# A change to a kernel

A Trainium2 kernel in raw Bass. Each change is traced through the code before it is run; then its result is given, and at the end why.

## The inputs

From the reference program:

~~~python
D_MODEL = 1024
BATCH = 1
SEQ = 256
DEPTH = 1
GDN_HEADS = 4
GDN_HEAD_DIM = 128
MLSTM_HEADS = 4
MLSTM_HEAD_DIM = 128
GDN_W = GDN_HEADS * GDN_HEAD_DIM
MLSTM_W = MLSTM_HEADS * MLSTM_HEAD_DIM
CONV_WIDTH = 4
GDN_CHUNK = 64
MLSTM_CHUNK = 64
PROJ_SIZES = (3 * GDN_W, GDN_W, GDN_HEADS, GDN_HEADS,
              2 * MLSTM_W, MLSTM_W, MLSTM_W, MLSTM_HEADS, MLSTM_HEADS)
PROJ_DIM = sum(PROJ_SIZES)
MEM_TOKENS = 256
XA_HEADS = 4
XA_HEAD_DIM = D_MODEL // XA_HEADS
PEER_HEADS = 8
PEER_N_KEYS = 128
PEER_N_EXPERTS = PEER_N_KEYS * PEER_N_KEYS
PEER_TOPK = 16
PEER_HALF = 128
PEER_QUERY_DIM = 2 * PEER_HALF
PEER_BLOCK = 128
NORM_EPS = 1e-6
DEPTH_2 = 2
N_A_LAYERS = DEPTH_2 // 2
N_B_LAYERS = DEPTH_2 - N_A_LAYERS
DN_ALPHA = (2.0 * DEPTH_2) ** 0.25
DN_BETA = (8.0 * DEPTH_2) ** -0.25
LN_EPS = 1e-5
FFN_DIM = int(math.ceil(8 * D_MODEL / 3 / 256)) * 256
SGU_HIDDEN = 4 * D_MODEL
SGU_HALF = SGU_HIDDEN // 2
SGU_GROUPS = 8
SGU_GROUP_DIM = SGU_HALF // SGU_GROUPS
def setup_inputs(seed=0):
    out = dict(first_inputs(seed))
    for name, value in second_inputs(seed + 1).items():
        if name != "x":
            out[name + "_2"] = value
    return out
def setup_inputs(seed=0):
    import zlib
    import numpy as np
    out = dict(_drawn_inputs(seed))
    spreads = {}
    factors = {'norm_mix_w': 5.847,
     'gdn_norm_w': 8.0,
     'mlstm_i_bias': 23.307,
     'mlstm_norm_w': 54.413,
     'norm_xa_w': 8.0,
     'norm_mem_w': 8.0,
     'norm_ffn_w': 64.0,
     'norm_final_w': 24.575,
     'rel_table_2': 3.962,
     'sgu_ln_g_2': 8.0,
     'sgu_ln_b_2': 51.489,
     'sgu_b_s_2': 4.709,
     'cmp_b1_2': 24.497}
    for name, (base, spread) in spreads.items():
        noise = np.random.default_rng([zlib.crc32(name.encode()), seed]).standard_normal(out[name].shape)
        drawn = base * np.exp(spread * noise) if base else spread * noise
        out[name] = jnp.asarray(drawn.astype(out[name].dtype))
    for name, factor in factors.items():
        out[name] = (out[name] * factor).astype(out[name].dtype)
    return out
~~~

## The kernel

This version passes the check below. Parts that the changes do not touch are left out, as marked.

~~~python
from contextlib import ExitStack, contextmanager
import numpy as np
import concourse.bass as bass
from concourse import mybir
F32 = mybir.dt.float32
U32 = mybir.dt.uint32
F32R = mybir.dt.float32r
ALU = mybir.AluOpType
ACT = mybir.ActivationFunctionType
AX_X = mybir.AxisListType.X
P = 128
D = 1024
# ... lines 13 to 17 left out
RING = 3
# ... lines 19 to 22 left out
HEADS = 4
# ... lines 24 to 28 left out
PEER_HEADS = 8
# ... lines 30 to 36 left out
NH = 16
KVG = 4
HDIM = 64
CMP_LEN = 32
NCOLS = 116
CMP_STRIDE = 16
NCMP = SEQ // CMP_STRIDE - CMP_LEN // CMP_STRIDE + 1
# ... lines 44 to 81 left out
class Signals:
    def __init__(self, nc, ctx, size):
        self.pools = [[ctx.enter_context(nc.semaphore(f"stage_{'even' if n == 0 else 'odd'}_{m}"))
# ... lines 85 to 87 left out
    def new(self):
        self.taken += 1
        return self.pools[self.stage % 2][self.taken - 1]
# ... lines 91 to 97 left out
class Weights:
# ... lines 99 to 128 left out
    def issue(self, sp, end):
        end = min(end, self.count)
        while self.issued < end:
# ... lines 132 to 136 left out
            last = min(start + units * per, end)
# ... lines 138 to 161 left out
        self.before = k.before
# ... lines 163 to 166 left out
    def high(self, act, n, i=0, per=0):
# ... lines 168 to 195 left out
    def finished(self, engine, n, i=0, per=0):
# ... lines 197 to 222 left out
        self.splits_eaten, self.highed, self.written, self.banks_read = splits_eaten, highed, written, banks_read
# ... lines 224 to 294 left out
    return act.activation(dst, src, ACT.Copy, scale=scale)
# ... lines 296 to 304 left out
        self.before = None
        self.gains_free = None
        self.sig = Signals(nc, ctx, 68)
# ... lines 308 to 324 left out
        self.psum = ctx.enter_context(nc.psum_tensor("banks", [P, 8, 512], F32))
# ... lines 326 to 342 left out
            def _(pool):
                self.sig.clear_other(pool)
# ... lines 345 to 360 left out
        def _(pool):
            self.sig.clear_other(pool)
def use_slot(pe, k, g, turn=None):
    pe.wait_ge(k.w.loaded[g % RING], 16 * ((g // RING if turn is None else turn) + 1))
def used_slot(engine, k, g, turn=None):
# ... lines 366 to 381 left out
        self.high, self.written = (k.sig.new() for _ in range(2))
def begin_program(k, begun, gain, bias, padded):
    a, block = k.a, k.open
    consts = a["constants"].rearrange("p (c n) -> p c n", n=P)
    @block.sync
    def _(sp):
        for i in range(TILES):
            sp.dma_start(k.x[:, i, :], a["x"][0][i * P:(i + 1) * P, :]).then_inc(begun.x_landed[i], 16)
        sp.dma_start(gain, a["norm_mix_w"].partition_broadcast(P).rearrange("p a d -> p (a d)")).then_inc(begun.gain_landed, 16)
        k.w.issue(sp, RING)
        sp.dma_start(k.cols[:, :], a["parameter_columns"]).then_inc(begun.cols_landed, 16)
        sp.dma_start(k.ones[:, :], consts[:, C_ONES, :]).then_inc(begun.ones_landed, 16)
    @block.scalar
    def _(act):
        act.dma_start(k.ident[:, :], consts[:, C_IDENT, :]).then_inc(begun.ident_landed, 16)
    @block.vector
    def _(dve):
        dve.memset(k.eps[:, 0:1], EPS).then_inc(k.boot, 1)
        dve.memset(k.eps[:, 1:2], LN_EPS).then_inc(k.boot, 1)
        dve.memset(padded[:, :, 0:3], 0.0).then_inc(begun.zeroed, 1)
        dve.memset(bias.table[32:33, :], NEG).then_inc(begun.zeroed, 1)
COL_MIX, COL_XA, COL_MEM, COL_FFN, COL_CONV, COL_B1 = 0, 8, 16, 24, 32, 112
def turn_chunks(pe, k, src, tile, ready, first=0, normed=None, own=range(8)):
# ... lines 405 to 412 left out
    for _ in range(n):
        pe.matmul(k.psum[:, 1, 0:P], k.ident[:, :], k.ones[:, :], start=True, stop=True)
def first_norm(k, ctx, begun, xn, gain):
    block = k.open
    stat = k.sb(ctx, "row_stats", [P, 3, TILES])
    warm = k.sb(ctx, "unused_root", [P, 1])
    squared, rooted, recip, normed, banks = (k.sig.new() for _ in range(5))
# ... lines 420 to 422 left out
    def _(act):
        act.wait_ge(k.boot, 2)
        act.activation(warm[:, :], k.eps[:, 0:1], ACT.Sqrt)
        for i in range(TILES):
            act.wait_ge(begun.x_landed[i], 16)
            act.activation(xn[:, i, :], k.x[:, i, :], ACT.Square, accum_out=stat[:, 0, i:i + 1]).then_inc(squared, 1)
            act.wait_ge(squared, i + 1)
            act.activation(stat[:, 1, i:i + 1], stat[:, 0, i:i + 1], ACT.Sqrt, bias=k.eps[:, 0:1], scale=1.0 / D
                           ).then_inc(rooted, 1)
        highs(act, 0, 2)
        begin.highs(act)
        highs(act, 2, 4)
# ... lines 435 to 450 left out
    def _(pe):
        pe.wait_ge(begun.ident_landed, 16)
        for i in range(TILES):
            turn_chunks(pe, k, xn[:, i, :], i, banks, 4, normed)
# ... lines 455 to 497 left out
        def _(sp):
            if along:
                along.load(sp)
            k.stream(sp)
# ... lines 502 to 593 left out
        def _(sp):
            if load:
                load_gains(k, sp, load[0], loaded, load[1])
            k.stream(sp)
            if load:
                sp.wait_ge(loaded, 32)
        @block.tensor
        def _(pe):
            for m in range(slots):
                split.ready(pe, m)
                wh, wl = split.rows(m)
                for r in range(2):
                    ins = down(pe, k, aT.at(slice(0, P), 2 * m + r), (wh[:, r, :], wl[:, r, :]), m == 0 and r == 0,
                               m == slots - 1 and r == 1)
                ins.then_inc(split.eaten, 1)
        take_act, take_dve = finish(ctx, block, lambda engine: split.finished(engine, slots - 1))
        @block.scalar
        def _(act):
            for m in range(slots):
                split.high(act, m)
            take_act(act)
        @block.vector
        def _(dve):
            for m in range(slots):
                split.low(dve, m)
            take_dve(dve)
# ... lines 620 to 622 left out
        own = slice(i * P, (i + 1) * P)
# ... lines 624 to 641 left out
def copy_to(k, dst):
    def finish(ctx, block, done):
        copied = k.sig.new()
# ... lines 645 to 655 left out
def project_and_normalise(k, s, begun, bias, padded, memT):
    g0 = k.w.take(MIXER_PANELS)
    with ExitStack() as ctx, k.stage() as block:
# ... lines 659 to 667 left out
        weighed = root[:, :, :].rearrange("p a n -> p (a n)").rearrange("p (b c n) -> p b c n", b=4, c=4)
# ... lines 669 to 672 left out
        tapped, shaped, squared, sums, rooted, inverted, normed, scaled, gates_landed, expd, logs, cums, turned, copied, gstep = \
# ... lines 674 to 680 left out
        def _(sp):
            sp.dma_start(mem, k.a["mem"][0].rearrange("(i p) d -> p i d", p=P)).then_inc(mem_landed, 16)
            for n, name in enumerate(("gdn_dt_bias", "gdn_a_log", "mlstm_i_bias", "mlstm_f_bias")):
                sp.dma_start(row[:, n, :], k.a[name].partition_broadcast(P).rearrange("p a h -> p (a h)")
                             ).then_inc(gates_landed, 16)
            k.w.issue(sp, 2 * RING)
            sp.dma_start(s.consts[:, :, :], k.a["constants"].rearrange("p (c n) -> p c n", n=P)).then_inc(k.masks_landed, 16)
            sp.dma_start(bias.table[0:32, :], k.a["rel_table_2"]).then_inc(k.table_landed, 16)
            sp.dma_start(bias.onehot[:, :], k.a["bucket_onehot"]).then_inc(k.table_landed, 16)
            k.stream(sp)
# ... lines 691 to 770 left out
        def _(act):
# ... lines 772 to 779 left out
            def copy_turned(n, bank, at):
                act.wait_ge(turned, n + 1)
                act.activation(s.natural[:, at:at + 4, :], bank4(k, bank), ACT.Copy).then_inc(copied, 1)
# ... lines 783 to 793 left out
            for m in range(MIXER_PANELS):
                if m + BUFFERS < MIXER_PANELS:
                    split.high(act, m + BUFFERS)
                if m == 9:
                    act.wait_ge(narrow_done, 1)
                    act.activation(s.gates[:, :, :], k.psum[:, 4, 0:TILES * 16].rearrange("p (i n) -> p i n", i=TILES),
                                   ACT.Copy).then_inc(narrow_read, 1)
                take(m)
                if m == 4:
                    for b in range(4):
                        act.wait_ge(mem_weighed, b + 1)
                        split_high(act, memT.hi[bank_part(b)], weighed[:, b, :, :]).then_inc(mem_high, 1)
# ... lines 806 to 828 left out
        def _(pool):
            pool.wait_ge(mem_low, 4)
            for n in range(2):
                pool.wait_ge(shaped, 2 * n + 2)
                part = s.conv[:, 4 * n:4 * n + 4, :]
                pool.tensor_tensor(sq[:, 4 * n:4 * n + 4, :], part, part, ALU.mult).then_inc(squared, 1)
            pool.wait_ge(shaped, CONVOLVED)
            pool.tensor_scalar(s.conv[:, 16:20, :], s.conv[:, 16:20, :], HD ** -0.5, None, ALU.mult).then_inc(scaled, 1)
        @block.vector
        def _(dve):
# ... lines 839 to 889 left out
            for m in range(MIXER_PANELS):
# ... lines 891 to 905 left out
                if m == 5:
                    for b in range(4):
                        dve.wait_ge(mem_high, b + 1)
                        split_low(dve, memT.lo[bank_part(b)], weighed[:, b, :, :], memT.hi[bank_part(b)]).then_inc(mem_low, 1)
# ... lines 910 to 918 left out
            for kind in range(2):
                for what in range(2):
                    src = k.psum[:, 6, 16 * what:16 * what + 16].rearrange("p (i t h) -> p t h i", i=TILES, t=2)
                    dve.tensor_copy(s.run[:, kind, what, :].rearrange("p (h i) -> p h i", h=HEADS),
                                    src[:, kind, :, :]).then_inc(copied, 1)
                for half in range(2):
                    src = k.psum[:, 6, 32 + 16 * half:48 + 16 * half].rearrange("p (i t h) -> p t h i", i=TILES, t=2)
                    dst = s.total[:, kind, :].rearrange("p (h i f) -> p h i f", h=HEADS, f=2)
                    dve.tensor_copy(dst[:, :, :, half], src[:, kind, :, :]).then_inc(copied, 1)
def gdn_prepare(k, s, bias):
    gc = s.run[:, 0, 0, :]
    with ExitStack() as ctx, k.stage() as block:
        def mats(name):
            return k.sb(ctx, name, [P, PAIRS, P])
        diag, low, up, rowexp, A, Y, W, X = (mats(n) for n in
            ("gc_diagonal", "decay_low", "decay_up", "row_exp", "A", "AtW", "inv_T", "inv"))
        B = [mats(f"A_level_{b}") for b in range(2)]
        vb, kbg = mats("v_beta"), mats("k_beta_exp")
        col = k.sb(ctx, "gdn_columns", [P, 4, PAIRS])
        vs, ps, acts, pools, picked, multiplied, squared, Ys, updated = (k.sig.new() for _ in range(9))
# ... lines 939 to 948 left out
        def _(sp):
            k.stream(sp)
# ... lines 951 to 994 left out
        def _(act):
            act.activation(col[:, 1, :], gc, ACT.Exp).then_inc(acts, 1)
            act.wait_ge(vs, 3)
            act.activation(col[:, 2, :], col[:, 3, :], ACT.Exp).then_inc(acts, 1)
            act.wait_ge(vs, 5)
            act.activation(low[:, :, :], low[:, :, :], ACT.Exp).then_inc(acts, 1)
            act.wait_ge(vs, 6)
            act.activation(up[:, :, :], up[:, :, :], ACT.Exp).then_inc(acts, 1)
            act.activation(rowexp[:, :, :], both(0), ACT.Exp).then_inc(acts, 1)
            act.activation(s.glast[:, 0, :], s.total[:, 0, :], ACT.Exp).then_inc(acts, 1)
            for n in range(2, 2 * LEVELS):
                act.wait_ge(multiplied, n - 1)
                act.activation(Y[:, half(n % 2), :], part(1, n % 2), ACT.Copy).then_inc(Ys, 1)
            act.wait_ge(ps, 3)
            act.activation(s.u[:, :, :], both(0), ACT.Copy).then_inc(acts, 1)
            act.activation(s.wT[:, :, :], both(1), ACT.Copy).then_inc(acts, 1)
        @block.gpsimd
        def _(pool):
            k.sig.clear_other(pool)
            pool.dma_start(k.a["bias_rows"].rearrange("p h x -> h p x"),
                           bias.rows[:, :].unsqueeze(1).broadcast_to([NH, P, DISTS])).then_inc(k.bias_stored, 16)
            pool.wait_ge(vs, 2)
            pool.tensor_tensor(vb[:, :, :], vn, over_last(col[:, 0, :], P), ALU.mult).then_inc(pools, 1)
            pool.wait_ge(squared, 2)
            pool.wait_ge(vs, 7)
# ... lines 1020 to 1026 left out
        def _(pe):
            pe.wait_ge(vs, 1)
# ... lines 1029 to 1042 left out
            for level in range(1, LEVELS):
                steps = (2 * level, 2 * level + 1)
# ... lines 1045 to 1064 left out
def key_query_products(k, s, bias):
    with k.stage() as block:
        ps, copied, spread, bias_made = (k.sig.new() for _ in range(4))
        @block.sync
        def _(sp):
            k.stream(sp)
        @block.tensor
        def _(pe):
            for kind, (q0, k0) in enumerate(((0, 4), (12, 16))):
                for e in range(PAIRS):
                    t = slice((e % 2) * P, (e % 2 + 1) * P)
                    ins = pe.matmul(k.psum[:, 2 * kind + e // 4, (e % 4) * P:(e % 4 + 1) * P],
                                    s.conv[:, k0 + e // 2, t], s.conv[:, q0 + e // 2, t], start=True, stop=True)
                ins.then_inc(ps, 1)
            pe.wait_ge(k.table_landed, 32)
            pe.matmul(k.psum[0:NH, 4, :], bias.table[:, :], bias.onehot[:, :], start=True, stop=True).then_inc(spread, 1)
        @block.vector
        def _(dve):
            dve.wait_ge(ps, 1)
            dve.tensor_copy(s.qk_raw[:, :, :], k.psum[:, 0:2, :].rearrange("p b (a n) -> p (b a) n", n=P)).then_inc(copied, 1)
        @block.scalar
        def _(act):
            act.wait_ge(ps, 2)
            act.activation(s.mqk_raw[:, :, :], k.psum[:, 2:4, :].rearrange("p b (a n) -> p (b a) n", n=P),
                           ACT.Copy).then_inc(copied, 1)
            act.wait_ge(spread, 1)
            act.activation(bias.rows[:, :], k.psum[0:NH, 4, :], ACT.Copy).then_inc(bias_made, 1)
        k.idle_pool(block)
def memory_and_recurrences(k, s, memT):
# ... lines 1094 to 1098 left out
    with ExitStack() as ctx, k.stage() as block:
# ... lines 1100 to 1107 left out
        S = [k.sb(ctx, f"gdn_state_{n}", [P, HEADS, HD]) for n in range(2)]
# ... lines 1109 to 1111 left out
        vs, ps, acts, pools, landed, gained, panel_done, panel_read = (k.sig.new() for _ in range(8))
        ws, outs, dstate, mouts, mdstate, vns, decayed, gds, mds, rd, mrd = (k.sig.new() for _ in range(11))
# ... lines 1114 to 1119 left out
        def spread(n):
            first = (3, 5, 3)[n]
            return k.psum[:, first:first + 2, :].rearrange("p b (a n) -> p (b a) n", n=P)
        def quad(bank, p=slice(0, P)):
            return k.psum[p, bank, :].rearrange("p (h d) -> p h d", h=HEADS)
        def two(bank, p=slice(0, P)):
# ... lines 1126 to 1132 left out
        def _(sp):
            sp.dma_start(gain[:, 0:HD], k.a["gdn_norm_w"].partition_broadcast(P).rearrange("p a d -> p (a d)")).then_inc(landed, 16)
            sp.dma_start(gain[:, HD:], k.a["mlstm_norm_w"].partition_broadcast(P).rearrange("p a d -> p (a d)")).then_inc(landed, 16)
            k.stream(sp)
            sp.wait_ge(k.bias_stored, 16)
        @block.tensor
        def _(pe):
            def broadcast(n, at):
                pe.wait_ge(vs, at)
# ... lines 1142 to 1166 left out
            def delta(n):
# ... lines 1168 to 1181 left out
                ins.then_inc(outs, 1)
            def memory_cell(n):
                tile, p = place(n)
                if n == 0:
                    pe.wait_ge(vs, 33)
# ... lines 1187 to 1232 left out
        def _(dve):
# ... lines 1234 to 1248 left out
            def gdn_decay(n):
                dve.wait_ge(gds, n)
                if n >= 2:
                    dve.wait_ge(outs, n)
# ... lines 1253 to 1291 left out
            total = bl_all.rearrange("p (h n) -> p h n", h=HEADS)
# ... lines 1293 to 1371 left out
        def _(act):
            def delta_out(n):
                tile, p = place(n)
                act.wait_ge(outs, n + 1)
                act.activation(s.go[p, tile, :, :], quad(1, p), ACT.Copy).then_inc(rd, 1)
            def cell_out(n):
# ... lines 1378 to 1380 left out
                act.activation(by_bank(s.mden[p, tile, :, :]), two(3, p)[:, :, :, HD:V1], ACT.Copy).then_inc(mrd, 1)
            def copy(f):
                split.finished(act, f)
                dst = s.mem_kT[:, 2 * f:2 * f + 2, :] if f < 4 else s.mem_v[:, :, (f - 4) * COLS:(f - 3) * COLS]
                act.activation(dst, bank2(k, 7 * (f % 2)), ACT.Copy).then_inc(panel_read, 1)
# ... lines 1386 to 1390 left out
            act.wait_ge(vs, 26)
# ... lines 1392 to 1397 left out
            act.wait_ge(vs, 30)
# ... lines 1399 to 1425 left out
            act.wait_ge(vs, 33)
# ... lines 1427 to 1432 left out
        def _(pool):
            k.sig.clear_other(pool)
            pool.memset(s.v1[:, :, :, HD:HD + 1], 1.0).then_inc(pools, 1)
            pool.tensor_copy(s.v1[:, :, :, 0:HD], s.mv[:, :, :].rearrange("p i (h d) -> p i h d", h=HEADS)).then_inc(pools, 1)
            pool.wait_ge(acts, 3)
            pool.tensor_tensor(s.kw[:, :, :], s.natural[:, 16:24, :], over_last(c[:, WGT, :], P), ALU.mult).then_inc(pools, 1)
            pool.wait_ge(landed, 32)
            z = s.z[:, :, :].rearrange("p i (h d) -> p (i h) d", h=HEADS)
            pool.tensor_tensor(z, z, over_middle(gain[:, 0:HD], PAIRS), ALU.mult).then_inc(gained, 1)
            pool.tensor_tensor(s.mo[:, :, :], s.mo[:, :, :], over_middle(gain[:, HD:], TILES), ALU.mult).then_inc(gained, 1)
def mixer_output(k, s, dst, gains):
    with ExitStack() as ctx, k.stage() as block:
        banks, high, written = (k.sig.new() for _ in range(3))
# ... lines 1446 to 1449 left out
        def _(sp):
            for n, name in enumerate(("norm_xa_w", "norm_ffn_w")):
                sp.dma_start(gains[:, n, :], k.a[name].partition_broadcast(P).rearrange("p a d -> p (a d)")
                             ).then_inc(gains_landed, 16)
            k.stream(sp)
        @block.scalar
        def _(act):
            begin.highs(act)
            highs(act)
        @block.vector
        def _(dve):
            begin.lows(dve)
            lows(dve)
        @block.tensor
        def _(pe):
            for i in range(TILES):
                for n, heads in enumerate((s.go, s.mh)):
                    for h in range(HEADS):
                        ins = pe.transpose(k.psum[:, 4 + 2 * i + n, h * P:(h + 1) * P], heads[:, i, h, :], k.ident[:, :])
                    ins.then_inc(banks, 1)
        k.idle_pool(block)
        k.before = Before((written, 4), (high, 4), (written, 4), parts=lambda m, i: 2 * i + m // 2 + 1)
# ... lines 1472 to 1477 left out
class MixerState:
    def __init__(self, k, ctx):
# ... lines 1480 to 1491 left out
        self.total = sb("chunk_totals", [P, 2, HEADS * NCHUNK])
# ... lines 1493 to 1496 left out
        def heads(first):
# ... lines 1498 to 1511 left out
    def mask(self, n):
        return self.consts[:, n, :]
def attend_memory(k, qT, kT, v):
    DH = D // HEADS
    scale = DH ** -0.5
    with ExitStack() as ctx, k.stage() as block:
# ... lines 1518 to 1520 left out
        scored, maxed, negated, expd, recip, scaled, turned, copied, mixed, high, written = (k.sig.new() for _ in range(11))
        highs, lows = split_banks(k, 4, k.xT, mixed, high, written)
        begin, before = Beginning(k), k.before
        @block.sync
        def _(sp):
            k.stream(sp)
        @block.tensor
        def _(pe):
# ... lines 1529 to 1536 left out
            for h in range(HEADS):
# ... lines 1538 to 1542 left out
                ins.then_inc(turned, 1)
            for h in range(HEADS):
                pe.wait_ge(copied, h + 1)
# ... lines 1546 to 1567 left out
        def _(act):
            act.wait_ge(*before.splits_eaten)
            begin.highs(act)
            for e in range(PAIRS):
                h, i = e // 2, e % 2
                act.wait_ge(negated, h + 1)
                act.activation(prob[:, e, :], k.psum[:, h, i * SEQ:(i + 1) * SEQ], ACT.Exp, bias=c[:, 1, e:e + 1],
                               scale=scale, accum_out=c[:, 2, e:e + 1]).then_inc(expd, 1)
            for h in range(HEADS):
                act.wait_ge(turned, h + 1)
                act.activation(probT[:, h, :, :], bank2(k, 4 + h), ACT.Copy).then_inc(copied, 1)
            highs(act)
        k.idle_pool(block)
        k.before = Before((written, 4), (high, 4), (written, 4), parts=lambda m, i: m + 1)
# ... lines 1582 to 1619 left out
        self.gate = sb("picked_gates", TILES, PICKS)
        self.col = sb("gate_sums", 2, TILES * PEER_HEADS)
class ExpertTiles:
# ... lines 1623 to 1629 left out
        self.first = 2 * ((g0 + PEER_HEADS) % RING)
# ... lines 1631 to 1635 left out
        own = slice(half * D // 2, (half + 1) * D // 2)
        return self.hi[:, n % 2, own], self.lo[:, n % 2, own]
    def load(self, sp, n):
        if n < 6:
            last = self.g0 + PEER_HEADS - RING + n // 2
            sp.wait_ge(self.k.w.used[last % RING], last // RING + 1)
# ... lines 1642 to 1667 left out
def pick_and_run_experts(k, room):
    g0 = k.w.take(PEER_HEADS)
    with ExitStack() as ctx, k.stage() as block:
# ... lines 1671 to 1685 left out
        def _(sp):
            sp.dma_start(numbers[:, :], k.a["constants"][:, C_IOTA * P:(C_IOTA + 1) * P]).then_inc(numbered, 16)
            sp.dma_start(r.keysT[:, :, :], k.a["peer_sub_keys"].rearrange("d (m n) -> d m n", n=KEYS)).then_inc(landed, 16)
            k.stream(sp)
            for n in range(2 * KEYS):
                tiles.load(sp, n)
# ... lines 1692 to 1694 left out
        def _(pe):
# ... lines 1696 to 1727 left out
            def turn_picks():
# ... lines 1729 to 1733 left out
                ins.then_inc(turned, 1)
                pe.wait_ge(vs, 5)
                for i in range(TILES):
                    ins = pe.transpose(k.psum[:, 5, i * P:(i + 1) * P], r.gate[:, i, :], k.ident[:, :])
                ins.then_inc(turned, 1)
# ... lines 1739 to 1775 left out
        def _(act):
            def queries(m):
                split.finished(act, m)
                act.activation(r.qT[:, 2 * m:2 * m + 2, :], bank2(k, m % 4), ACT.Copy).then_inc(q_copied, 1)
            def scores(h):
                act.wait_ge(scored, h + 1)
                act.activation(r.score[:, h, :, :], k.psum[:, 4 + h % 2, :].rearrange("p (a n) -> p a n", a=4),
                               ACT.Copy).then_inc(score_copied, 1)
# ... lines 1784 to 1793 left out
            def place(g, done):
                act.wait_ge(made, g + 1)
                src = k.psum[:, g % 4, :].rearrange("p (q m) -> p m q", q=GROUP)
                act.activation(acts[:, done:, GROUP * g:GROUP * (g + 1)], src[:, done:, :], ACT.Copy).then_inc(placed, 1)
# ... lines 1798 to 1813 left out
            for m in range(KEYS):
# ... lines 1815 to 1817 left out
                if m == DEPTH - 2:
                    act.wait_ge(vs, 2)
                    act.activation(r.gate[:, :, :].rearrange("p i n -> p (i n)"),
                                   r.best[:, :, :, :].rearrange("p i h n -> p (i h n)"), ACT.Exp).then_inc(expd, 1)
                if m == DEPTH + 1:
                    act.wait_ge(turned, 1)
                    act.activation(picksT[:, 0:2, :], bank2(k, 4), ACT.Copy).then_inc(copied, 1)
# ... lines 1825 to 1836 left out
        def _(pool):
            k.sig.clear_other(pool)
            for h in range(PEER_HEADS):
                pool.wait_ge(hits, h + 1)
                part = r.hit[h % 2][:, :, :, :]
                pool.tensor_tensor(part, part, r.topf[:, h, :, :].unsqueeze(2).broadcast_to([P, 4, TOPK, TOPK]),
                                   ALU.mult).then_inc(chosen, 1)
        @block.vector
        def _(dve):
# ... lines 1846 to 1851 left out
            def step(ins):
# ... lines 1853 to 1871 left out
            def head(h, between):
# ... lines 1873 to 1891 left out
                flat = lambda ap: ap[:, :, :, :].rearrange("p i s n -> p (i s n)")
# ... lines 1893 to 1953 left out
            dve.wait_ge(turned, 2)
            dve.tensor_copy(picksT[:, 2, :], k.psum[:, 5, 0:SEQ]).then_inc(copied, 1)
            dve.wait_ge(copied, 2)
# ... lines 1957 to 1979 left out
def final_norm(k):
    with ExitStack() as ctx, k.stage() as block:
# ... lines 1982 to 1984 left out
        banks, high, written, normed = (k.sig.new() for _ in range(4))
        highs, lows = split_turned(k, 4, k.xT, banks, high, written)
        begin = Beginning(k)
        landed, squares, rooted, vs = (k.sig.new() for _ in range(4))
        @block.sync
        def _(sp):
            sp.dma_start(gain[:, :], k.a["norm_final_w"].partition_broadcast(P)).then_inc(landed, 16)
            k.stream(sp)
        @block.tensor
        def _(pe):
            for i in range(TILES):
                turn_chunks(pe, k, k.x[:, i, :], i, banks, 4, normed)
        @block.scalar
        def _(act):
            for i in range(TILES):
                act.activation(sq[:, i, :], k.x[:, i, :], ACT.Square, accum_out=stat[:, 0, i:i + 1]).then_inc(squares, 1)
            act.wait_ge(squares, TILES)
            act.activation(stat[:, 1, :], stat[:, 0, :], ACT.Sqrt, bias=k.eps[:, 0:1], scale=1.0 / D).then_inc(rooted, 1)
            begin.highs(act)
            highs(act)
        @block.vector
        def _(dve):
            link = linker(dve, vs)
            dve.wait_ge(rooted, 1)
            link(dve.reciprocal(stat[:, 2, :], stat[:, 1, :]))
            dve.wait_ge(landed, 16)
            for i in range(TILES):
                for n in range(2):
                    part = k.x[:, i, n * D // 2:(n + 1) * D // 2]
                    dve.scalar_tensor_tensor(part, part, stat[:, 2, i:i + 1], gain[:, n * D // 2:(n + 1) * D // 2],
                                             ALU.mult, ALU.mult).then_inc(normed, 1)
            begin.lows(dve)
            lows(dve)
        k.idle_pool(block)
        k.before = Before((written, 4), (high, 4), (written, 4), ((written, 1),))
# ... lines 2020 to 2023 left out
class PostNorm:
    def __init__(self, k, ctx, split, gains, which, slots, final=False, squares=None, last=False):
        self.last = last
# ... lines 2027 to 2047 left out
    def low(self, dve, b):
        dst = self.k.xT
        dve.wait_ge(self.highed, b + 1)
        split_low(dve, dst.lo[bank_part(b)], bank4(self.k, 4 + b), dst.hi[bank_part(b)]).then_inc(self.written, 1)
# ... lines 2052 to 2099 left out
        self.k.before = Before((self.tile_done, TILES), (self.highed, 4), (self.written, 4), ((self.written, 1),),
                               turn=self.turn_last)
# ... lines 2102 to 2116 left out
    own = slice(i * P, (i + 1) * P)
# ... lines 2118 to 2128 left out
        def _(sp):
            norm.load(sp)
            k.stream(sp)
            norm.store(sp)
# ... lines 2133 to 2154 left out
        def _(act):
            for m in range(slots):
                split.high(act, m)
            norm.scalar(act)
        @block.vector
        def _(dve):
            for m in range(slots):
                split.low(dve, m)
            norm.vector(dve)
        k.idle_pool(block)
        norm.ends()
class RmsNorm:
# ... lines 2167 to 2175 left out
    def low(self, dve, b):
        dst = self.k.xT
        dve.wait_ge(self.highed, b + 1)
        split_low(dve, dst.lo[bank_part(b)], bank4(self.k, 4 + b), dst.hi[bank_part(b)]).then_inc(self.written, 1)
# ... lines 2180 to 2234 left out
        self.k.before = Before((self.tile_done, TILES), (self.highed, 4), (self.written, 4), ((self.written, 1),),
                               turn=self.turn_last)
# ... lines 2237 to 2242 left out
        def _(sp):
            k.stream(sp)
# ... lines 2245 to 2266 left out
        def _(act):
            for m in range(slots):
                split.high(act, m)
            norm.scalar(act)
        @block.vector
        def _(dve):
            for m in range(slots):
                split.low(dve, m)
            norm.vector(dve)
        k.idle_pool(block)
        norm.ends()
def swiglu(k, gains, which, final=False, compress=None):
# ... lines 2279 to 2284 left out
    with ExitStack() as ctx, k.stage() as block:
# ... lines 2286 to 2292 left out
        def first(u, n):
            return n if u == 0 else 3 * u - 1 + n
        def last(u):
            return 3 * u + 4 if u < UNITS - 1 else 3 * UNITS - 1
        @block.sync
        def _(sp):
            norm.load(sp)
            k.stream(sp)
            norm.store(sp)
# ... lines 2302 to 2345 left out
        def _(pe):
            def unit(u, i):
                up(pe, u, i)
                if compress and u == 1:
                    compress.out(pe)
                    pe.wait_ge(compress.copied, 3)
# ... lines 2352 to 2387 left out
        def _(dve):
            def gate(u, i):
# ... lines 2390 to 2415 left out
GATED = SGU_HALF // COLS
FIRST_MIX = GATED + 4
def spatial_gating(k, gains):
# ... lines 2419 to 2421 left out
    with ExitStack() as ctx, k.stage() as block:
# ... lines 2423 to 2441 left out
        def _(sp):
            k.w.issue(sp, g0 + RING + 1)
            sp.dma_start(wsT[:, :, :], a["sgu_w_s_2"].rearrange("s (g t) -> s g t", g=SGU_GROUPS)).then_inc(ws_landed, 16)
            sp.dma_start(causal[:, :], a["constants"][:, C_CAUSAL_T * P:(C_CAUSAL_T + 1) * P]).then_inc(ws_landed, 16)
            sp.dma_start(bs[:, :, :].rearrange("p g t -> p (g t)"),
                         a["sgu_b_s_2"][0].rearrange("g t -> (g t)").partition_broadcast(P)).then_inc(ws_landed, 16)
            k.w.issue(sp, g0 + RING + 3)
            for n, name in enumerate(("sgu_ln_g_2", "sgu_ln_b_2")):
                sp.dma_start(gb[:, n, :], a[name][0].partition_broadcast(P)).then_inc(gb_landed, 16)
            k.w.issue(sp, g0 + 2 * GATED)
            norm.load(sp)
            k.stream(sp)
            norm.store(sp)
# ... lines 2455 to 2541 left out
        def _(dve):
# ... lines 2543 to 2560 left out
            def gate(g):
# ... lines 2562 to 2602 left out
            last = 2 * GATED - 1
# ... lines 2604 to 2628 left out
class CompressEnd:
# ... lines 2630 to 2636 left out
        self.turned, self.gelud, self.outs, self.copied = (self.k.sig.new() for _ in range(4))
    def turn(self, pe):
        k, n60 = self.k, KVG * NCMP
        for n in range(2):
# ... lines 2641 to 2643 left out
            ins.then_inc(self.turned, 1)
    def gelu(self, act):
        k, n60 = self.k, KVG * NCMP
        for n in range(2):
            act.wait_ge(self.turned, n + 1)
# ... lines 2649 to 2651 left out
    def out(self, pe):
# ... lines 2653 to 2658 left out
        ins.then_inc(self.outs, 1)
# ... lines 2660 to 2664 left out
        ins.then_inc(self.outs, 1)
    def copy(self, dve):
        k, s = self.k, self.s
        dve.wait_ge(self.outs, 1)
        for h in range(2):
            dve.tensor_copy(s.k_cmp[self.half[h], :, 0:NCMP],
                            k.psum[self.half[h], 2, 0:KVG * NCMP].rearrange("p (g n) -> p g n", g=KVG)).then_inc(self.copied, 1)
        dve.wait_ge(self.outs, 2)
        dve.tensor_copy(s.v_cmp[0:NCMP, :, :], k.psum[0:NCMP, 3, 0:KVG * HDIM].rearrange("p (g d) -> p g d", g=KVG)
                        ).then_inc(self.copied, 1)
def shared_kv(k, s, end):
# ... lines 2676 to 2679 left out
    with ExitStack() as ctx, k.stage() as block:
# ... lines 2681 to 2683 left out
        blocks = [k.sb(ctx, f"cmp_blocks_{n}", [P, J, KVG, NCMP]) for n in range(2)]
        pe_cols = k.sb(ctx, "cmp_pe_columns", [P, 2 * J])
        landed, panel_read, paired, blocked, summed, copied = (k.sig.new() for _ in range(6))
# ... lines 2687 to 2689 left out
        def _(sp):
            sp.dma_start(pe_cols[:, :], k.a["cmp_pe_2"]).then_inc(landed, 16)
            sp.dma_start(end.w2[:, :, :, :], k.a["cmp_w2_2"].rearrange("s (c p) d -> p s c d", p=P)).then_inc(landed, 16)
            k.w.issue(sp, c0 + RING)
            sp.wait_ge(k.bias_stored, 16)
            view = bass.AP(k.a["bias_rows"].tensor, SEQ // 2 - 1, [[NH * DISTS - 1, P], [DISTS, NH], [1, BIAS_W]])
            sp.dma_start(s.bias[:, :, :], view).then_inc(k.bias_spread, 16)
            k.stream(sp)
# ... lines 2698 to 2727 left out
        def _(act):
            for m in range(BUFFERS):
                split.high(act, m)
            for m in range(SLOTS_KV):
                if m + BUFFERS < SLOTS_KV:
                    split.high(act, m + BUFFERS)
                split.finished(act, m)
                dst = natural[m] if m in natural else raw[m]
                act.activation(dst[:, :, :], bank2(k, m), ACT.Copy).then_inc(panel_read, 1)
            for n in range(2):
                used_slot(act, k, c0 + 2 * n + 1)
                act.activation(end.sums[:, n, :], k.psum[0:GN, 6 + n, 0:COLS], ACT.Copy).then_inc(summed, 1)
        @block.vector
        def _(dve):
# ... lines 2742 to 2747 left out
            def positions(n):
                dve.wait_ge(paired, 2 * KVG * (n + 1))
                dve.wait_ge(landed, 32)
                for j in range(J):
                    src = two[n][:, :, 2 * j:2 * j + CMP_STRIDE * (NCMP - 1) + 1:CMP_STRIDE]
                    ins = dve.tensor_scalar(blocks[n][:, j, :, :], src, pe_cols[:, J * n + j:J * n + j + 1], None, ALU.add)
                ins.then_inc(blocked, 1)
            def keys(which, dst):
                dve.wait_ge(panel_read, which + 1)
                for g in range(KVG):
                    for h in range(2):
                        dve.tensor_copy(dst[half[h], g, :], raw[which][half[g % 2], g // 2, :]).then_inc(copied, 1)
# ... lines 2760 to 2772 left out
        k.before = Before((split.eaten, SLOTS_KV), banks_read=((panel_read, SLOTS_KV), (summed, 2), (copied, 16)))
def sparse_attention(k, s, gains):
    with ExitStack() as ctx:
        qT = k.sb(ctx, "nsa_q_T", [P, DC, SEQ])
        gates = k.sb(ctx, "nsa_gates", [P, TILES, 3 * NH])
        query_and_attend(k, s, qT, gates)
    out_and_norm(k, k.xT, 4, gains, 4)
def query_and_attend(k, s, qT, gates):
    A, B = SEQ // 2, SEQ
    QUERIES, WIDTH = 4, 3 * NH
    g0 = k.w.take(QUERIES)
    with ExitStack() as ctx, k.stage() as block:
# ... lines 2785 to 2787 left out
        narrow_landed, narrow_high, narrow_low, narrow_done, narrow_read = (k.sig.new() for _ in range(5))
        even_read, odd_read = (k.sig.new() for _ in range(2))
        masks = k.sb(ctx, "cmp_masks", [P, 2, 16])
        gatesT = k.sb(ctx, "nsa_gates_T", [WIDTH, SEQ])
        gates_turned = k.sig.new()
        first = [k.sb(ctx, f"scores_first_{b}", [P, 2, 2, A]) for b in range(3)]
        second = [k.sb(ctx, f"scores_second_{b}", [P, 2, 2, B]) for b in range(3)]
        cs = [k.sb(ctx, f"cmp_scores_{b}", [P, 2, TILES, 16]) for b in range(3)]
        turned_sets = 4
        pT = [k.sb(ctx, f"probabilities_T_{b}", [P, 2, 2, A]) for b in range(turned_sets)]
# ... lines 2798 to 2803 stand in the diff
        def parts(h):
            return h // 4, slice((h % 2) * HDIM, (h % 2 + 1) * HDIM)
        @block.sync
        def _(sp):
            lo = C_MISC * P + 16
            sp.dma_start(masks[:, :, :], k.a["constants"][:, lo:lo + 32].rearrange("p (i n) -> p i n", i=2)).then_inc(landed, 16)
            k.stream(sp)
# ... lines 2811 to 2836 left out
        def scores(pe, pair):
            heads = (2 * pair, 2 * pair + 1)
# ... lines 2839 to 2842 left out
            for i, first_bank, n in ((1, 0, B), (0, 1, A)):
                for branch, keys in enumerate((s.k_sel, s.k_win)):
                    for h in heads:
# ... lines 2846 to 2848 left out
                for h in heads:
                    g, p = parts(h)
                    ins = pe.matmul(k.psum[:, 2 * (h % 2) + 1, B + 16 * i:B + 16 * i + NCMP],
                                    qT[p, h // 2, i * P:(i + 1) * P], s.k_cmp[p, g, 0:NCMP], start=True, stop=True)
            ins.then_inc(scored, 1)
        def turn(pe, h):
# ... lines 2855 to 2861 stand in the diff
                pe.transpose(k.psum[:, 4, branch * B:branch * B + A], first[b][:, hh, branch, :], k.ident[:, :])
                pe.transpose(k.psum[:, 4, branch * B + A:(branch + 1) * B], second[b][:, hh, branch, 0:A], k.ident[:, :])
                pe.transpose(k.psum[:, 5, branch * A:(branch + 1) * A], second[b][:, hh, branch, A:B], k.ident[:, :])
            for i in range(TILES):
                ins = pe.transpose(k.psum[0:NCMP, 5, B + i * A:B + (i + 1) * A], cs[b][:, hh, i, 0:NCMP], k.ident[:, :])
# ... lines 2867 to 2873 stand in the diff
                queries_read(pe, 2 + j)
            def each(out, left, right, start, stop):
                for h in heads:
                    g, p = parts(h)
                    ins = pe.matmul(k.psum[p, 6 + j % 2, out], left(slice(g * HDIM, (g + 1) * HDIM), g), right(h % turned_sets),
                                    start=start, stop=stop)
                return ins
            each(slice(0, SEQ), lambda d, g: s.v_cmp[0:NCMP, g, :], lambda b: cT[b][0:NCMP, :], True, False)
            for branch, v in enumerate((s.v_sel, s.v_win)):
                each(slice(0, SEQ), lambda d, g: v[:, 0, d], lambda b: pT[b][:, branch, :, :].rearrange("p i t -> p (i t)"),
                     False, False)
                ins = each(slice(A, B), lambda d, g: v[:, 1, d], lambda b: pT_last[b][:, branch, :], False, branch == 1)
            ins.then_inc(outs, 1)
        @block.tensor
        def _(pe):
            queries(pe, 0)
            gate_products(pe)
            for n in range(NH // 2 + 3):
                if n < NH // 2:
# ... lines 2893 to 2897 left out
                if n == NH // 2:
                    pe.wait_ge(biased, 3 * NH // 2)
                    stand_in(pe, k, 6)
                if n == NH // 2 + 1:
                    stand_in(pe, k, 4)
                    pe.wait_ge(expd, NH // 2)
                    stand_in(pe, k, 12)
                if 2 <= n < NH // 2 + 2:
# ... lines 2906 to 2908 left out
                if n >= NH // 2 + 1:
# ... lines 2910 to 2912 left out
                if 2 <= n < NH // 2 + 2:
# ... lines 2914 to 2916 left out
        def spread(ap, n):
            return ap.unsqueeze(3).broadcast_to([P, 2, 2, n])
        def mask(dve, q):
            own = cs[q % 3][:, :, :, 0:NCMP]
            dve.wait_ge(expd, q + 1)
            dve.tensor_tensor(own, own, masks[:, :, 0:NCMP].unsqueeze(1).broadcast_to([P, 2, TILES, NCMP]), ALU.mult).then_inc(vs, 1)
        def total(dve, q):
            b = q % 3
            dve.wait_ge(vs, 5 * q + 1)
            dve.tensor_reduce(c[b][:, 1, :, :, 0], cs[b][:, :, :, 0:NCMP], AX_X, ALU.add).then_inc(vs, 1)
        def guard(dve, q):
            dve.wait_ge(vs, 5 * q + 2)
            dve.tensor_scalar(flat(q, 1), flat(q, 1), 1e-30, None, ALU.max).then_inc(vs, 1)
        def inverse(dve, q):
            dve.wait_ge(vs, 5 * q + 3)
            dve.reciprocal(flat(q, 2), flat(q, 1)).then_inc(vs, 1)
        def gate(dve, q):
            dve.wait_ge(vs, 5 * q + 4)
# ... lines 2935 to 2952 stand in the diff
            if q >= 3:
                dve.wait_ge(turned, 2 * q - 4)
            both = lambda bank, n: k.psum[:, bank:bank + 3:2, 0:2 * n].rearrange("p h (a n) -> p h a n", a=2)
            near = lambda lo, n: s.bias[:, h:h + 2, lo:lo + n].unsqueeze(2).broadcast_to([P, 2, 2, n])
            dve.tensor_tensor(second[b][:, :, :, :], both(0, B), near(0, B), ALU.add).then_inc(biased, 1)
            dve.tensor_tensor(first[b][:, :, :, :], both(1, A), near(P, A), ALU.add).then_inc(biased, 1)
            for i in range(TILES):
                x = P * (TILES - 1 - i) + CMP_LEN - 1
                ins = dve.tensor_tensor(cs[b][:, :, i, 0:NCMP], k.psum[:, 1:4:2, B + 16 * i:B + 16 * i + NCMP],
# ... lines 2962 to 2967 stand in the diff
            dve.wait_ge(biased, 3 * q + 2)
            dve.tensor_reduce(c[b][:, 0, :, 0, 1:3], first[b][:, :, :, :], AX_X, ALU.max, negate=True).then_inc(negmax, 1)
            between()
            dve.wait_ge(biased, 3 * q + 3)
# ... lines 2972 to 2977 stand in the diff
                dve.wait_ge(high, j + 1)
                split_low(dve, k.xT.lo[:, j, :], k.psum[:, 6 + j % 2, 0:SEQ], k.xT.hi[:, j, :]).then_inc(written, 1)
            def queries_out(m):
                split.finished(dve, m)
                dve.tensor_scalar(qT[:, 2 * m:2 * m + 2, :], bank2(k, 6), HDIM ** -0.5, None, ALU.mult).then_inc(even_read, 1)
            for m in range(BUFFERS):
# ... lines 2984 to 2990 left out
            for n in range(NH // 2 + 1):
                if n == 0:
                    pair(dve, n, None)
                elif n < NH // 2:
                    if n == 1:
                        dve.wait_ge(narrow_read, 2)
                    pair(dve, n, n - 1)
# ... lines 2998 to 3008 stand in the diff
        def _(act):
            def exps(q):
                b = q % 3
                for i, scored_of, done in ((1, second, 1), (0, first, 2)):
                    act.wait_ge(negmax, 3 * q + done)
                    for hh in range(2):
# ... lines 3015 to 3019 left out
                for hh in range(2):
                    for i in range(TILES):
                        ins = act.activation(cs[b][:, hh, i, 0:NCMP], cs[b][:, hh, i, 0:NCMP], ACT.Exp,
                                             bias=c[b][:, 0, hh, i, 0:1])
                ins.then_inc(expd, 1)
            def copy(h):
                act.wait_ge(turned, h + 1)
# ... lines 3027 to 3035 stand in the diff
                split_high(act, k.xT.hi[:, j, :], k.psum[:, 6 + j % 2, 0:SEQ]).then_inc(high, 1)
            def queries_out(m):
                split.finished(act, m)
                act.activation(qT[:, 2 * m:2 * m + 2, :], bank2(k, 7), ACT.Copy, scale=HDIM ** -0.5).then_inc(odd_read, 1)
            act.dma_start(narrow[:, :, :], k.a["nsa_gates_w"]).then_inc(narrow_landed, 16)
            for m in range(BUFFERS):
                split.high(act, m)
# ... lines 3043 to 3047 left out
            for n in range(NH // 2 + 3):
                if 2 <= n < NH // 2 + 2:
                    copy(2 * (n - 2))
                    copy(2 * (n - 2) + 1)
                if n < NH // 2:
                    exps(n)
                if n == 0:
                    queries_out(1)
                    act.wait_ge(gates_turned, 1)
                    act.activation(gates[:, :, :], k.psum[:, 5, SEQ:SEQ + TILES * WIDTH].rearrange("p (i n) -> p i n", i=TILES),
                                   ACT.Copy).then_inc(narrow_read, 1)
                if n == 3:
                    queries_out(3)
                if n == NH // 2:
                    begin.highs(act)
# ... lines 3063 to 3069 stand in the diff
        gains = k.sb(ctx, "norm_gain_bias", [P, 2, D])
        ctx.enter_context(k.lasting_splits())
        with k.joined_stages():
            final_norm(k)
            swiglu(k, gains, 0)
# ... lines 3075 to 3084 left out
def slots_of(packed, first=0):
    return lambda u: packed[bass.ds(first + u, 1), :, :].rearrange("o p n -> p (o n)")
# ... lines 3087 to 3110 left out
def packed_weights(inputs):
    w_in, wkv, sgu = inputs["w_in"][0], inputs["xa_wkv"][0], inputs["sgu_w_in_2"][0]
    every = range(0, D, COLS)
    starts = [first + COLS * u for first, n in ((0, 6), (2056, 4), (1536, 2), (3080, 2), (3592, 2)) for u in range(n)]
# ... lines 3115 to 3128 left out
    out["nsa_gates_w"] = inputs["nsa_w_qg_2"][0][:, D:].reshape(DC, P, 3 * NH).transpose(1, 0, 2)
# ... lines 3130 to 3198 left out
~~~

## The check

Each version is built for the chip and then run in the instruction-level simulator with its race detector on. The run must end, and the outputs must be finite and agree with the reference within bounds. A version can fail by a data race, a semaphore race, a deadlock, NaN or inf, wrong values, a read of memory that it has not written, or a refusal by the build. The simulator fills memory that was never written with NaN and refuses most reads of bytes that still belong to an earlier tile.

## Change 1, to the kernel above

~~~diff
--- before.py
+++ after.py
@@ -2798,6 +2798,7 @@
         pT_last = [k.sb(ctx, f"probabilities_last_T_{b}", [P, 2, A]) for b in range(turned_sets)]
         cT = [k.sb(ctx, f"cmp_probabilities_T_{b}", [16, SEQ]) for b in range(turned_sets)]
         c = [k.sb(ctx, f"softmax_columns_{b}", [P, 3, 2, TILES, 3]) for b in range(3)]
+        last_copied = k.sig.new()
         landed, scored, biased, negmax, expd, vs, weighed, turned, copied, outs, high, written = \
             (k.sig.new() for _ in range(12))
         begin = Beginning(k)
@@ -2855,7 +2856,8 @@
             b, hh = h // 2 % 3, h % 2
             pe.wait_ge(weighed, h // 2 + 1)
             if h >= 1:
-                pe.wait_ge(copied, 3 * h)
+                pe.wait_ge(copied, 2 * h)
+                pe.wait_ge(last_copied, h)
             else:
                 pe.wait_ge(narrow_read, 2)
             for branch in range(2):
@@ -2867,7 +2869,8 @@
             ins.then_inc(turned, 1)
         def mix(pe, j):
             heads = (2 * j, 2 * j + 1)
-            pe.wait_ge(copied, 3 * heads[1] + 3)
+            pe.wait_ge(copied, 2 * heads[1] + 2)
+            pe.wait_ge(last_copied, heads[1] + 1)
             if j >= 2:
                 pe.wait_ge(written, j - 1)
             else:
@@ -2935,18 +2938,21 @@
             weight = c[q % 3][:, 2, :, :, :]
             dve.tensor_tensor(weight, weight, gates[:, :, 6 * q:6 * q + 6].rearrange("p i (h n) -> p h i n", h=2), ALU.mult
                               ).then_inc(vs, 1)
-        def weigh(dve, q):
+        def weigh(pool, q):
             b = q % 3
-            dve.wait_ge(vs, 5 * q + 5)
+            pool.wait_ge(vs, 5 * q + 5)
             own = cs[b][:, :, :, 0:NCMP]
-            dve.tensor_tensor(own, own, spread(c[b][:, 2, :, :, 0], NCMP), ALU.mult)
-            dve.tensor_tensor(first[b][:, :, :, :], first[b][:, :, :, :], spread(c[b][:, 2, :, 0, 1:3], A), ALU.mult)
-            dve.tensor_tensor(second[b][:, :, :, :], second[b][:, :, :, :], spread(c[b][:, 2, :, 1, 1:3], B), ALU.mult
-                              ).then_inc(weighed, 1)
+            pool.tensor_tensor(first[b][:, :, :, :], first[b][:, :, :, :], spread(c[b][:, 2, :, 0, 1:3], A), ALU.mult)
+            pool.tensor_tensor(second[b][:, :, :, :], second[b][:, :, :, :], spread(c[b][:, 2, :, 1, 1:3], B), ALU.mult)
+            pool.tensor_tensor(own, own, spread(c[b][:, 2, :, :, 0], NCMP), ALU.mult).then_inc(weighed, 1)
+        @block.gpsimd
+        def _(pool):
+            for q in range(NH // 2):
+                weigh(pool, q)
         def flat(q, kind):
             return c[q % 3][:, kind, :, :, :].rearrange("p h i n -> p (h i n)")
         def pair(dve, q, last):
-            steps = [mask, total, guard, inverse, gate, weigh] if last is not None else []
+            steps = [mask, total, guard, inverse, gate] if last is not None else []
             between = lambda: steps and steps.pop(0)(dve, last)
             b, h = q % 3, 2 * q
             dve.wait_ge(scored, q + 1)
@@ -2962,6 +2968,8 @@
                                         s.bias[:, h:h + 2, x:x + CMP_STRIDE * (NCMP - 1) + 1:CMP_STRIDE], ALU.add)
             ins.then_inc(biased, 1)
             between()
+            if q >= 2:
+                copy_last(dve, 2 * (q - 2))
             dve.wait_ge(biased, 3 * q + 1)
             dve.tensor_reduce(c[b][:, 0, :, 1, 1:3], second[b][:, :, :, :], AX_X, ALU.max, negate=True).then_inc(negmax, 1)
             between()
@@ -2972,6 +2980,14 @@
             dve.tensor_reduce(c[b][:, 0, :, :, 0], cs[b][:, :, :, 0:NCMP], AX_X, ALU.max, negate=True).then_inc(negmax, 1)
             for _ in range(3):
                 between()
+            if q >= 2:
+                copy_last(dve, 2 * (q - 2) + 1)
+        def copy_last(dve, h):
+            dve.wait_ge(turned, h + 1)
+            if h >= turned_sets:
+                dve.wait_ge(outs, (h - turned_sets) // 2 + 1)
+            dve.tensor_copy(pT_last[h % turned_sets][:, :, :].rearrange("p a n -> p (a n)"), k.psum[:, 5, 0:B]
+                            ).then_inc(last_copied, 1)
         @block.vector
         def _(dve):
             def output(j):
@@ -2998,11 +3014,15 @@
                     if n == 1:
                         queries_out(2)
                 else:
-                    for step in (mask, total, guard, inverse, gate, weigh):
+                    for step in (mask, total, guard, inverse, gate):
                         step(dve, n - 1)
+                    copy_last(dve, 2 * (n - 2))
+                    copy_last(dve, 2 * (n - 2) + 1)
                     begin.lows(dve)
                 if n >= 4:
                     output(n - 4)
+            for h in (NH - 2, NH - 1):
+                copy_last(dve, h)
             for j in range(NH // 2 - 3, NH // 2):
                 output(j)
         @block.scalar
@@ -3027,9 +3047,7 @@
                 b = h % turned_sets
                 if h >= turned_sets:
                     act.wait_ge(outs, (h - turned_sets) // 2 + 1)
-                flat = lambda ap: ap.rearrange("p a n -> p (a n)")
                 act.activation(pT[b][:, :, :, :].rearrange("p a i n -> p (a i n)"), k.psum[:, 4, :], ACT.Copy).then_inc(copied, 1)
-                act.activation(flat(pT_last[b][:, :, :]), k.psum[:, 5, 0:B], ACT.Copy).then_inc(copied, 1)
                 act.activation(cT[b][0:NCMP, :], k.psum[0:NCMP, 5, B:2 * B], ACT.Copy).then_inc(copied, 1)
             def output(j):
                 act.wait_ge(outs, j + 1)
@@ -3063,7 +3081,7 @@
                 if n >= 3:
                     output(n - 3)
         k.idle_pool(block)
-        k.before = Before((written, NH // 2), (high, NH // 2), (written, NH // 2), ((copied, 3 * NH),),
+        k.before = Before((written, NH // 2), (high, NH // 2), (written, NH // 2), ((copied, 2 * NH), (last_copied, NH)),
                           parts=lambda m, i: 2 * m + 2)
 def second_block(k):
     with ExitStack() as ctx:
~~~

### Trace

1. The hunks, in order.
 - a: a new signal `last_copied`.
 - b: `turn` waits `copied >= 2*h` and `last_copied >= h`, guarding PSUM banks 4 and 5.
 - c: `mix` waits `copied >= 2*heads[1]+2` and `last_copied >= heads[1]+1`.
 - d: `weigh` moves from DVE to Pool, with the `own` product last. A new `@block.gpsimd` runs it for q = 0..7. It touches `cs`, `first`, `second`, `c`, `vs`, `weighed`.
 - e, f, g: `pair` has five steps. DVE `copy_last` copies bank 5 columns 0:256 to `pT_last`, waiting on `turned` and `outs`.
 - h: the DVE tail drops `weigh` and adds `copy_last` for heads 12..15.
 - i: ACT `copy` loses its bank 5 columns 0:256 copy.
 - j: the `Before` counts follow.

2. Hunk a: `Signals(nc, ctx, 68)` sets the pool size. The shown code cannot give the stage's total, since several signal-taking parts and any stage joining are left out. No overflow can be claimed.

3. Pool operands: all lie in SBUF. `first[b]` is [P,2,2,128], `second[b]` is [P,2,2,256] and `own` is [P,2,2,15], each beside a broadcast of a [P,2,2] part of `c`. The experts' Pool code already multiplies a rank-4 tile by a broadcast with `ALU.mult`. No PSUM operand reaches Pool, so this closes as legal.

4. Are Pool's inputs ready? Five DVE steps each add 1 to `vs`, so q=0 needs 5, q=3 needs 20 and q=7 needs 40. `mask` first waits `expd >= q+1`, which follows ACT's exponentials, and the `vs` chain carries that order to Pool. `own` is written by `mask` and read by `total`, both before `vs >= 5*q+5`. Inputs close.

5. Does one increment on the last Pool instruction cover all three? The three products write different tiles, so none depends on another. The Trainium skill's GPSIMD page says each core finishes its share of N before N+1, and that completion joins all eight cores. Completion of the third therefore covers the first two, and `weighed` closes.

6. Can DVE refill a tile Pool still uses? `pair(3)` writes set 0 after `turned >= 2`, meaning turns 0 and 1, and each turn waited `weighed >= 1`. For q=7 it waits `turned >= 10`, so heads 8 and 9 of pair 4 are turned and `weighed >= 5` has passed. The old columns of `c[b]` are read only by that weigh. Reuse closes by `dve.wait_ge(turned, 2 * q - 4)`.

7. The steps list: the printed `pair` calls `between()` three times and then three more, six calls for five steps. The sixth finds `steps` empty and does nothing. `copy_last` is defined after `pair` but before the vector body calls it.

8. Pool registration: `k.idle_pool(block)` remains beside the new gpsimd body. `begin_program` and `first_norm` both register bodies on `k.open`, so several bodies per engine in one block are already used. What `idle_pool` adds in a joined stage is left out. If it emits `clear_other`, that clear follows the weighs in Pool's stream and names the other stage's signals. No printed line makes it clear one used here.

9. Writes to bank 5: turn 0 waits `narrow_read >= 2`. Turn 1 waits `copied >= 2` and `last_copied >= 1`; turn 15 waits 30 and 15. ACT now makes exactly two copies per head and DVE one, so both readers have finished before PE overwrites banks 4 and 5.

10. Lifetime of `pT_last`: `mix(0)` waits `copied >= 4` and `last_copied >= 2`; `mix(7)` waits 32 and 16. `copy_last(4)` waits `outs >= 1`, head 13 waits 5 and head 15 waits 6. Slot 4%4=0 was last read by `mix(0)`, and slot 15%4=3 (head 11) by `mix(5)`. This closes.

11. Is there a wait cycle? Some PE lines are left out, but `copy(2*(n-2))` on ACT and the loop bounds fit turns for pair n-2 and mixes for n-3. At n=2, DVE's `copy_last(0)` needs turn 0, which needs weigh 0, whose five steps ran in `pair(1)` or earlier in `pair(2)`. By `steps` with `last = q-1`, they belong to `pair(1)`. Turn 1 then needs the DVE copy of head 0, which stands before the end of `pair(2)`.

12. A middle trip, n=5: `copy_last(6)` needs `turned >= 7` and `outs >= 2`. `copy_last(7)` needs `turned >= 8` and `outs >= 2`. Turn 6 needs `last_copied >= 6`, supplied by pair 4. No cycle shows.

13. The tail: at n=8 DVE finishes the steps for q=7, so `vs` = 40 and Pool can release pair 7. It copies heads 12 and 13, needing `outs >= 5`, then does `begin.lows` and `output(4)`. Copies 14 and 15 need `outs >= 6`. `mix(7)` needs `written >= 6`, given by `output(5)` after those copies. With the inferred PE placement, this closes.

14. Does the new division of bank 5 keep its readers apart? ACT runs `act.wait_ge(turned, h + 1)`, copies bank 4, then reads `k.psum[0:NCMP, 5, B:2 * B]`. DVE runs `dve.wait_ge(turned, h + 1)` and reads `k.psum[:, 5, 0:B]`. The columns are disjoint, 256:512 against 0:256. Both reads are in bank 5, and partitions 0..14 share quadrant 0.

15. For head 0, `turned` = 1 releases both engines. ACT waits on no `last_copied`, and DVE waits on no `copied` before its copy. For head 4 the added `outs >= 1` is common to both and orders neither read against the other. Head 15 has the same shape with `outs >= 6`. ACT's bank 4 copy is only a delay in front of its bank 5 read; DVE's start moves with its own queue. The pair is unordered for all 16 heads.

16. Is a read against a read harmless? The Trainium skill's PSUM page says no: different engines in one bank and quadrant collide, ScalarE-read with VectorE-read included, even at disjoint columns, and colliding reads return wrong data. Before the change ACT made all three copies in its own order, so the change introduces this conflict. Later waits protect PE's overwrite and do not separate the reads.

17. `Before` now asks `copied >= 32` and `last_copied >= 16`, which match 2*16 and 16. The next user of the banks is guarded.

18. Arithmetic, reuse and counts hold. The earliest fault is the unordered ACT and DVE access to bank 5, quadrant 0, possible from head 0 on. Whether their intervals meet depends on queue timing, and byte overlap alone would not show it. The forecast is a PSUM bank conflict, with doubt about whether the check treats two unordered reads as such. Signal capacity stays unresolved.

Verdict before the run: it fails with a data race (chance of passing: 46 in 100).

### Result

The version failed with a data race.

~~~text
PsumBankConflict: PSUM bank conflict (core 0): Activation READ(banks) and the earlier DVE READ(banks) both use PSUM bank 5, partitions 0-31, and nothing orders them: the earlier instruction is DVE instruction #2331 and engine Activation is only synchronized with DVE instructions through #2324.
Prior Instruction I-22272 : DVE TensorCopy wait:S[stage_odd_18]>=1 out=[dt.float32@probabilities_last_T_0_set:[[256, 128], [1, 256]]] in=[dt.float32@banks_set+2560:[[4096, 128], [1, 256]]]  update:S[stage_odd_10]++1
Current Instruction I-22522 : ACT Activation out=[dt.float32@cmp_probabilities_T_0_set:[[256, 15], [1, 256]]] in=[dt.float32@banks_set+2816:[[4096, 15], [1, 256]], 0, 1, 0] func=ActivationFunctionType.Copy  update:S[stage_odd_19]++1
~~~

## Trying a fix

Steps 14 to 16 found this fault. In the message, DVE #2331 (I-22272) reads bank 5 into `pT_last`, and Activation I-22522 reads it into `cT`; ACT is synchronized only through DVE #2324. Making ACT wait for `last_copied` supplies the missing order for every head.

~~~diff
--- before.py
+++ after.py
@@ -3049,4 +3049,5 @@
                     act.wait_ge(outs, (h - turned_sets) // 2 + 1)
                 act.activation(pT[b][:, :, :, :].rearrange("p a i n -> p (a i n)"), k.psum[:, 4, :], ACT.Copy).then_inc(copied, 1)
+                act.wait_ge(last_copied, h + 1)
                 act.activation(cT[b][0:NCMP, :], k.psum[0:NCMP, 5, B:2 * B], ACT.Copy).then_inc(copied, 1)
             def output(j):
~~~

ACT now reads bank 5 only after DVE's copy of the same head. The next DVE copy follows a turn that waits for `copied >= 2*h`, so the opposite order closes too. Signal totals and counts stay unchanged. The new risk is a wait cycle, but `pair(q)` needs only `exps(q-1)`, which ACT issues before the delayed copies, and the tail also drains. Left-out PE lines and Pool's newly registered body remain smaller doubts. Chance of passing: 84 in 100.

The patched version passed the check.

The run confirms that the added order satisfies the check without deadlock; the patched version was not run on a chip. The patch cures the fault. It gives up the overlap of the two bank 5 reads, and ACT's later instructions now also stand behind DVE's copy. The forecast's "`pair(q)` needs only `exps(q-1)`" is false: its second `copy_last` needs turn 2q-3, hence ACT's delayed copies of head 2q-4. That closes, because the first `copy_last` comes earlier.

## Why change 1 failed

The rule is on the Trainium skill's PSUM page: two engines on one bank and quadrant conflict, read against read included. The page measured ScalarE-read with VectorE-read raising `PSUM_COLLISION`, mostly with wrong data, so on the chip the copies could be wrong whenever the reads overlap in time. In the passing kernel both bank 5 copies stood on ACT, one in-order queue.

The trace in hindsight. Steps 14 to 16 decided it. Step 6 has a false sentence: "The old columns of `c[b]` are read only by that weigh". ACT's exponentials also read `bias=c[b][:, 0, hh, i, 0:1]`, `guard` and `inverse` read kind 1 (`flat(q, 1)`), and `gate` reads kind 2; those reads precede the weigh through `expd` and `vs`, so the reuse still closes. The other counts hold when recounted. Steps 2 and 8 rested on left-out lines, and step 11 on inferred PE placement. The result settles step 18's doubt: the check does reject two unordered reads. The failing version reached simulation, and the patched version keeps `last_copied` and takes no further signal, so signal capacity sufficed; its pass also supports the tail traced in step 13, now with ACT waiting for DVE's copies as well.

To carry over. When one of several copies out of a PSUM bank moves to another engine, check whether the copies left behind read the same bank and quadrant. Disjoint columns and a shared wait on the producer do not order two readers.
